# A change to a kernel

A Trainium2 kernel in Tile for eight cores. Each change is traced through the code before it is run; then its result is given, and at the end why.

## The inputs

From the reference program:

~~~python
D_MODEL = 1024
BATCH = 1
SEQ = 512
DEPTH = 1
GRID_W = 64
CTX_LEN = 256
EPS = 1e-6
GLA_HEADS = 4
GLA_DK = D_MODEL // 2 // GLA_HEADS
GLA_DV = D_MODEL // GLA_HEADS
GLA_QK = GLA_HEADS * GLA_DK
GLA_V = GLA_HEADS * GLA_DV
GLA_RANK = 16
GLA_TAU = 16.0
GLA_CHUNK = 64
SSM_INNER = 2 * D_MODEL
SSM_HEADDIM = 64
SSM_HEADS = SSM_INNER // SSM_HEADDIM
SSM_GROUPS = 4
SSM_HPG = SSM_HEADS // SSM_GROUPS
SSM_STATE = 128
SSM_BC = SSM_GROUPS * SSM_STATE
SSM_CONV = 4
CONV_LEFT = 2
SSM_CONV_DIM = SSM_INNER + 2 * SSM_BC
SSM_CHUNK = 128
D_FF = ((8 * D_MODEL // 3 + 255) // 256) * 256
IN_WIDTHS = (GLA_QK, GLA_QK, GLA_V, GLA_V, GLA_RANK, GLA_RANK,
             SSM_INNER, SSM_INNER, SSM_BC, SSM_BC, SSM_HEADS, SSM_HEADS,
             D_MODEL, D_MODEL)
D_IN = sum(IN_WIDTHS)
kernel_name = "hybrid_gla_ssd_prefix_dit"
_first_inputs = setup_float32
_narrow_inputs = setup_float32
~~~

The reference program's inputs, by name, type and shape, before any split over the cores:

~~~text
x: bfloat16 [1, 512, 1024]
c: bfloat16 [1, 1024]
ctx: bfloat16 [1, 256, 1024]
c_ctx: bfloat16 [1024]
w_ada: bfloat16 [1, 1024, 6144]
b_ada: bfloat16 [1, 6144]
norm1_w: bfloat16 [1, 1024]
w_in: bfloat16 [1, 1024, 10336]
gla_up_f: bfloat16 [1, 16, 512]
gla_bias_f: bfloat16 [1, 512]
gla_up_b: bfloat16 [1, 16, 512]
gla_bias_b: bfloat16 [1, 512]
gla_norm_w: bfloat16 [1, 256]
conv_w: bfloat16 [1, 4, 3072]
conv_b: bfloat16 [1, 3072]
dt_bias_f: bfloat16 [1, 32]
dt_bias_b: bfloat16 [1, 32]
a_log_f: bfloat16 [1, 32]
a_log_b: bfloat16 [1, 32]
d_skip: bfloat16 [1, 32]
ssm_norm_w: bfloat16 [1, 2048]
w_pa: bfloat16 [1, 1024, 1024]
w_pb: bfloat16 [1, 2048, 1024]
w_out: bfloat16 [1, 1024, 1024]
norm2_w: bfloat16 [1, 1024]
w_gate: bfloat16 [1, 1024, 2816]
w_up: bfloat16 [1, 1024, 2816]
w_down: bfloat16 [1, 2816, 1024]
final_norm_w: bfloat16 [1024]
~~~

## The kernel

This version passes the check below. Parts that the changes do not touch are left out, as marked.

~~~python
import numpy as np
import ml_dtypes
import concourse.bass as bass
from concourse import mybir
ALL = ("core_a", "core_b", "hbm")
PAIR = ("core_a", "core_b")
BF = mybir.dt.bfloat16
F32 = mybir.dt.float32
AF = mybir.ActivationFunctionType
OP = mybir.AluOpType
EPS = 1e-6
NL = 7
def input_shard_spec():
    return {
        "ctx": (None, ALL, None), "norm2_w": (None, ALL), "final_norm_w": (ALL,),
        "gla_up_f": (None, None, PAIR), "gla_up_b": (None, None, PAIR),
        "gla_bias_f": (None, PAIR), "gla_bias_b": (None, PAIR),
        "gla_norm_w": (None, "hbm"),
        "dt_bias_f": (None, ALL), "dt_bias_b": (None, ALL),
        "a_log_f": (None, ALL), "a_log_b": (None, ALL),
        "d_skip": (None, ALL), "ssm_norm_w": (None, ALL),
        "w_pa": (None, None, ALL), "w_pb": (None, ALL, None), "w_out": (None, None, ALL),
        "w_gate": (None, None, ALL), "w_up": (None, None, ALL), "w_down": (None, ALL, None),
    }
def _consts():
# ... lines 26 to 33 left out
    for l in range(NL):
        L = 1 << l
# ... lines 36 to 49 left out
def kernel(tc, ins, outs):
    nc = tc.nc
    out = outs[0]
    RG = [list(range(8))]
# ... lines 54 to 61 left out
    def after(inst, d_):
        dep(inst.ins, d_.ins)
    def dep(a, b):
        tc.add_manual_dep(a, b.name, mybir.DependencyInfo(mybir.DependencyClass.Sync, mybir.DependencyReason.DATA), reason="order")
    with tc.sbuf_pool(name="sb", bufs=1) as sb, tc.psum_pool(name="ps", bufs=1) as psp:
        def T(shape, dt, name, tag=None, bufs=1):
            return sb.tile(shape, dt, name=name, tag=tag or name, bufs=bufs)
        def PS(shape=(128, 512), dt=F32, tag="g", bufs=None):
            bufs = {"g": 3, "pj": 2, "acc": 2, "x": 1}[tag]
            return psp.tile(list(shape), dt, name=tag, tag=tag, bufs=bufs)
        streams = []
        def stream():
            streams.append(f"st{len(streams)}")
            return streams[-1]
        def allgather(dst, src, ready=None):
            with tc.collective(replica_groups=RG, shared_outs=[dst], sems=1, stream=stream()) as cc:
                (recv,) = cc.sems
                if ready is not None:
                    dep(cc.barrier_signals[0], ready.ins)
                inc = cc.remote_dma_broadcast_einops(dst, src, remote_sem=recv, repeat="R p f -> S p R f")
                cc.wait_inc(recv, inc, acquire=[dst])
        def alltoall(dst, src):
            with tc.collective(replica_groups=RG, shared_outs=[dst], sems=1, stream=stream()) as cc:
                (recv,) = cc.sems
                inc = cc.remote_dma_broadcast_einops(dst, src, remote_sem=recv, rearrange="R p S f -> S p R f")
                cc.wait_inc(recv, inc, acquire=[dst])
# ... lines 88 to 112 left out
        for nm, wd in (("q", 512), ("k", 512), ("v", 1024), ("r", 1024), ("lr", 32), ("z", 2048), ("xs", 2048),
                       ("B", 512), ("C", 512), ("dtf", 32), ("dtb", 32), ("ga", 1024), ("gb", 1024)):
# ... lines 115 to 117 left out
        WCOL = {}
        Wt = []
        for gi, grp in enumerate(((("lr", 32), ("dtf", 4), ("dtb", 4), ("v", 128), ("k", 128), ("q", 128), ("xs", 256), ("B", 128), ("C", 128)),
# ... lines 121 to 125 left out
            Wt.append(T([128, 8, o], BF, f"W{gi}"))
        def ldw(nm, mul):
            c0, wd, gi = WCOL[nm]
            src = win[:, :, offs[nm]:offs[nm] + wd] if mul is None else win[:, :, bass.ds(mul * wd + offs[nm], wd)]
            return nc.sync.dma_start(out=Wt[gi][:, :, c0:c0 + wd], in_=src)
        def wc(nm, k, a=0, b=None):
            c0, wd, gi = WCOL[nm]
            return Wt[gi][:, k, c0 + a:c0 + (wd if b is None else b)]
# ... lines 134 to 164 left out
        xnE = xnEf[:].bitcast(BF)[:, :, 0:768].rearrange("p r (k t) -> p r k t", t=96)
# ... lines 166 to 171 left out
        vA = T([128, 69], F32, "vA")
        nc.vector.tensor_copy(vA[:], vps[:])
        def sdma(**kw):
            i_ = nc.sync.dma_start(**kw)
            after(i_, adacopy)
            return i_
# ... lines 178 to 185 left out
        for (t_, nf, nb) in ((dtb, "dt_bias_f", "dt_bias_b"), (alg, "a_log_f", "a_log_b")):
# ... lines 187 to 213 left out
        AB = T([128, 2, 2, 8], F32, "AB")
# ... lines 215 to 219 left out
        hT = T([128, 8, 768], BF, "hT")
# ... lines 221 to 231 left out
        wpa = T([128, 8, 128], BF, "wpa")
# ... lines 233 to 238 left out
        sdma(out=wout[:], in_=ins["w_out"][0].rearrange("(k p) n -> p k n", p=128))
        def proj(nm, a, b, t0, n, rows=128):
            p = PS((rows, n), tag="pj")
            for k in range(8):
                nc.tensor.matmul(p[:], lhsT=wc(nm, k, a, b), rhs=hT[:, k, t0:t0 + n], start=(k == 0), stop=(k == 7))
            return p
# ... lines 245 to 258 left out
        G = T([128, 6, 256], BF, "G")
# ... lines 260 to 340 left out
        for i in (4, 5, 0, 1, 2, 3):
            KO = T([128, 256], BF, f"KO{i}", tag="KO", bufs=2)
# ... lines 343 to 362 left out
        Qin = T([128, 4, 2, 128], BF, "Qin")
        oT = PS(tag="acc")
        for i in range(4):
            E = T([128, 16, 128], BF, f"E{i}", tag="E", bufs=2)
            for ch in range(4):
                p = PS()
                pa_ = p[:]
                for d in range(2):
                    for l in (2 * ch, 2 * ch + 1):
                        o_ = (l - 2 * ch) * 256
                        if l < NL:
                            L = 1 << l
# ... lines 375 to 384 left out
            KQ = T([128, 14, 128], BF, f"KQ{i}", tag="KQ", bufs=2)
# ... lines 386 to 393 left out
            for hb, sl_ in ((0, (0, 1, 2)), (1, (3, 4, 5))):
                p = PS((128, 3, 128))
                for n_, l in enumerate(sl_):
                    if l == 5:
                        nc.tensor.matmul(p[:, n_, :], lhsT=kT[:, i * 128:(i + 1) * 128], rhs=qT[:, i * 128:(i + 1) * 128], start=True, stop=True)
                    else:
                        nc.tensor.matmul(p[:, n_, :], lhsT=KQ[:, 2 * l, :], rhs=KQ[:, 2 * l + 1, :], start=True, stop=True, skip_group_check=True)
                    if l == 4:
                        for L, lv in ((32, 5), (64, 6)):
                            for a in range(0, 128, L):
                                b = a + L if (a // L) % 2 == 0 else a - L
                                nc.tensor.matmul(p[a:a + L, n_, b:b + L], lhsT=KQ[:, 2 * lv, a:a + L], rhs=KQ[:, 2 * lv + 1, b:b + L], start=True, stop=True, skip_group_check=True)
                nc.vector.tensor_tensor(out=attm[:, hb * 3:hb * 3 + 3, :], in0=p[:], in1=gmask[:, hb * 3:hb * 3 + 3, :], op=OP.mult)
            for l in range(6):
                nc.tensor.matmul(oT[:, i * 128:(i + 1) * 128], lhsT=vtok[:, i, :], rhs=attm[:, l, :], start=(l == 0 and i == 0), stop=False, skip_group_check=True)
        for d, order in ((0, (0, 1, 2, 3)), (1, (3, 2, 1, 0))):
            cur = Sg0[:, d, :]
            for n_, i in enumerate(order):
                Sg[d][i] = cur
                if n_ < 3:
                    p = PS((128, 128))
                    nc.tensor.matmul(p[:], lhsT=Kd[:, i, d * 128:(d + 1) * 128], rhs=vtok[:, i, :], start=True, stop=True)
                    nxt = T([128, 128], BF, f"gSb{d}{i}")
                    nc.vector.scalar_tensor_tensor(out=nxt[:], in0=cur, scalar=dec[:, i, d:d + 1], in1=p[:], op0=OP.mult, op1=OP.add)
                    cur = nxt[:]
        for i in range(4):
            sl = slice(i * 128, (i + 1) * 128)
            nc.tensor.matmul(oT[:, sl], lhsT=Sg[0][i], rhs=Qin[:, i, 0, :], start=False, stop=False, skip_group_check=True)
            nc.tensor.matmul(oT[:, sl], lhsT=Sg[1][i], rhs=Qin[:, i, 1, :], start=False, stop=True, skip_group_check=True)
        Wd = []
        for i in range(4):
            D = T([128, 2, 4, 128], BF, f"D{i}", tag="R", bufs=3)
            Es = T([128, 2, 4, 128], BF, f"Es{i}", tag="Es", bufs=2)
            for d, mk, lm in ((0, mLE, mGT), (1, mGE, mLT)):
                if d == 0:
                    nc.vector.tensor_tensor(out=D[:, d, :, :], in0=mk.unsqueeze(1).to_broadcast([128, 4, 128]),
                                            in1=dt[:, i, 0:4].unsqueeze(2).to_broadcast([128, 4, 128]), op=OP.mult)
                else:
                    for e in range(4):
                        nc.scalar.mul(D[:, d, e, :], mk, dt[:, i, 4 * d + e:4 * d + e + 1])
                p = PS(tag="x")
                nc.tensor.matmul(p[:], lhsT=lm, rhs=D[:, d, :, :], start=True, stop=True)
                for e in range(4):
                    eslast = nc.scalar.activation(Es[:, d, e, :], p[:, e * 128:(e + 1) * 128], AF.Exp, scale=nAexp[:, 4 * d + e:4 * d + e + 1])
            nc.vector.tensor_tensor(out=D[:], in0=D[:], in1=Es[:], op=OP.mult)
            W = T([128, 4, 128], BF, f"W{i}", tag=f"Wd{i}")
            nc.vector.tensor_tensor(out=W[:], in0=D[:, 0, :, :], in1=D[:, 1, :, :], op=OP.add)
            Wd.append(W)
        cdiag = T([128, 16, 128], BF, "cdiag")
        ddiag = T([128, 2, 128], BF, "ddiag")
        def mkdiag(ct):
            for j in range(4):
                nc.vector.tensor_scalar(out=cdiag[:, ct * 4 + j, :], in0=ident, scalar1=vB[:, 4 + 4 * ct + j:5 + 4 * ct + j], scalar2=None, op0=OP.mult)
        uT = T([128, 4, 768], BF, "uT")
        xcT = T([128, 4, 768], BF, "xcT")
        def cproj(ct):
            nm, a = (("xs", 0), ("xs", 128), ("B", 0), ("C", 0))[ct]
            p = proj(nm, a, a + 128, 0, 512)
            nc.vector.tensor_copy(uT[:, ct, 0:512], p[:])
            if ct < 3:
                p = proj(nm, a, a + 128, 512, 256)
                nc.vector.tensor_copy(uT[:, ct, 512:768], p[:])
        def conv(ct):
            mkdiag(ct)
            parts = [(0, 512, 64)] + ([(512, 256, 256)] if ct < 3 else [])
            for (t0, n, w) in parts:
                p = PS((128, n), tag="pj")
                pv = p[:].rearrange("p (r t) -> p r t", t=w)
                uv = uT[:, ct, t0:t0 + n].rearrange("p (r t) -> p r t", t=w)
                for idx, j in enumerate((2, 0, 1, 3)):
                    d = j - 2
                    lo, hi = max(0, -d), min(w, w - d)
                    nc.tensor.matmul(pv[:, :, lo:hi], lhsT=cdiag[:, ct * 4 + j, :], rhs=uv[:, :, lo + d:hi + d],
                                     start=(idx == 0), stop=(idx == 3), skip_group_check=True)
                si = nc.scalar.activation(xcT[:, ct, t0:t0 + n], p[:], AF.Silu, bias=vB[:, ct:ct + 1])
                after(si, elast)
                after(si, eslast)
# ... lines 471 to 479 left out
        ada2E = T([128, 8, 4], F32, "ada2E")
        allgather(ada2E[:], ada2[:])
        cst3 = T([128, 3], BF, "cst3")
        for n_, v_ in enumerate((256, 512, 1024)):
            nc.vector.memset(cst3[:, n_:n_ + 1], 1.0 / v_)
        for h in range(2):
            nc.vector.tensor_scalar(out=wpb[:, h, :], in0=wpb[:, h, :], scalar1=vA[:, 64 + h:65 + h], scalar2=None, op0=OP.mult)
        for j in range(2):
            nc.vector.tensor_scalar(out=ddiag[:, j, :], in0=ident, scalar1=vA[:, 67 + j:68 + j], scalar2=None, op0=OP.mult)
        wfd = T([128, 128], BF, "wfd")
        nc.vector.tensor_scalar(out=wfd[:], in0=ident, scalar1=vB[:, 21:22], scalar2=None, op0=OP.mult)
        wf = T([128, 8704], BF, "wf", tag="W0")
        wg = wf[:, 0:2816].rearrange("p (k n) -> p k n", n=352)
        wu = wf[:, 2816:5632].rearrange("p (k n) -> p k n", n=352)
        wd = wf[:, 5632:8704].rearrange("p (k n) -> p k n", n=1024)
        nc.sync.dma_start(out=wg, in_=ins["w_gate"][0].rearrange("(k p) n -> p k n", p=128))
        nc.sync.dma_start(out=wu, in_=ins["w_up"][0].rearrange("(k p) n -> p k n", p=128))
        nc.sync.dma_start(out=wd[:, 0:2, :], in_=ins["w_down"][0, 0:256, :].rearrange("(k p) n -> p k n", p=128))
        nc.sync.dma_start(out=wd[0:96, 2, :], in_=ins["w_down"][0, 256:352, :])
        for ct in range(4):
            conv(ct)
        ET = mybir.EngineType
        with tc.manual_schedule(engines={ET.PE, ET.DVE, ET.Activation}):
            fq = []
            def pump(n):
                for _ in range(n):
                    if fq:
                        fq.pop(0)()
            def qproj(nm, a, b, post):
                cell = {}
                def mk(k):
                    def f():
                        if k == 0:
                            cell["p"] = PS((128, 512), tag="pj")
                        nc.tensor.matmul(cell["p"][:], lhsT=wc(nm, k, a, b), rhs=hT[:, k, 0:512], start=(k == 0), stop=(k == 7))
                        if k == 7:
                            post(cell["p"])
                    return f
                fq.extend(mk(k) for k in range(8))
            rt = T([128, 512], BF, "rt")
            sqa = T([128, 512], BF, "sqa", tag="s1", bufs=3)
            nc.scalar.activation(sqa[:], oT[:], AF.Square)
            qproj("r", 0, 128, lambda p: nc.scalar.activation(rt[:], p[:], AF.Silu))
            zt = T([128, 2, 2, 256], BF, "zt")
            for h in range(2):
                qproj("z", h * 128, (h + 1) * 128,
                      lambda p, h=h: nc.scalar.activation(zt[:, :, h, :], p[:].rearrange("p (s t) -> p s t", s=2), AF.Silu))
            tgs = []
            for nm in ("ga", "gb"):
                t_ = T([128, 512], BF, "t" + nm)
                tgs.append(t_)
                qproj(nm, 0, 128, lambda p, t_=t_: nc.scalar.activation(t_[:], p[:], AF.Tanh, scale=0.5))
            oaPf = T([128, 260], F32, "oaP")
            oaP = oaPf[:].bitcast(BF)
            oaEf = T([128, 8, 260], F32, "oaE")
            oaE = oaEf[:].bitcast(BF)
            def oasend():
                p = PS((128, 4), tag="x")
                for i in range(4):
                    nc.tensor.matmul(p[:, i:i + 1], lhsT=sqa[:, i * 128:(i + 1) * 128], rhs=cst3[:, 0:1], start=True, stop=True)
                nc.vector.scalar_tensor_tensor(out=oaP[:, 0:512], in0=oT[:], scalar=vA[:, 66:67], in1=rt[:], op0=OP.mult, op1=OP.mult)
                nc.vector.tensor_scalar(out=oaPf[:, 256:260], in0=p[:], scalar1=EPS / 2, scalar2=None, op0=OP.add)
                allgather(oaEf[:], oaPf[:])
            xtok = T([128, 6, 256], BF, "xtok")
            Btok = T([128, 6, 128], BF, "Btok")
            def tokmaj(i):
                p = PS((128, 384), BF)
                for ct in range(3):
                    nc.tensor.transpose(p[:, ct * 128:(ct + 1) * 128], xcT[:, ct, i * 128:(i + 1) * 128], ident)
                nc.scalar.copy(xtok[:, i, :], p[:, 0:256])
                nc.scalar.copy(Btok[:, i, :], p[:, 256:384])
            def mkxd(i):
                xv = xtok[:, i, :].unsqueeze(1).to_broadcast([128, 2, 256])
                xdv = xd[:, i, :].rearrange("p (d n) -> p d n", d=2)
                nc.vector.tensor_tensor(out=xdv, in0=xdv, in1=xv, op=OP.mult)
            v4 = lambda t_: t_.rearrange("p (e q) -> p e q", q=64)
            Ss = [[None] * 4, [None] * 4]
            cur = [None, None]
            def scan(d, i):
                p = PS((128, 256))
                nc.tensor.matmul(p[:], lhsT=Btok[:, i, :], rhs=xd[:, i, d * 256:(d + 1) * 256], start=True, stop=True)
                sc[d, i] = p
            sc = {}
            s2s = {}
            def sdec(d, i):
                s2 = s2s[d, i] = T([128, 256], BF, f"sS{d}{i}", tag="sS", bufs=2)
                if d == 1:
                    nc.vector.tensor_tensor(out=v4(s2[:]), in0=v4(cur[d][:]), in1=esb[:, i, 4 * d:4 * d + 4].unsqueeze(2).to_broadcast([128, 4, 64]), op=OP.mult)
                else:
                    for e in range(4):
                        nc.scalar.activation(s2[:, e * 64:(e + 1) * 64], cur[d][:, e * 64:(e + 1) * 64], AF.Copy, scale=es[:, i, 8 + e:9 + e])
            def sadd(d, i):
                nx = i + 1 if d == 0 else i - 1
                cur[d] = T([128, 256], BF, f"sSb{d}{nx}")
                nc.vector.tensor_tensor(out=cur[d][:], in0=s2s[d, i][:], in1=sc[d, i][:], op=OP.add)
                Ss[d][nx] = cur[d]
            Ms = [None] * 4
            def mkM(i):
                Ms[i] = T([128, 4, 128], BF, f"M{i}")
                nc.vector.tensor_tensor(out=Ms[i][:], in0=Wd[i][:], in1=cb[:, i, :].unsqueeze(1).to_broadcast([128, 4, 128]), op=OP.mult)
            yTs = [None, None]
            def ylocal(s):
                yT = yTs[s] = PS((128, 2, 256), tag="acc")
                for h in range(2):
                    nc.tensor.matmul(yT[:, h, :], lhsT=ddiag[:, h, :], rhs=xcT[:, h, s * 256:(s + 1) * 256], start=(h == 0), stop=False, skip_group_check=True)
                for h in range(2):
                    for j in range(2):
                        i = 2 * s + j
                        for e2 in range(2):
                            e = 2 * h + e2
                            nc.tensor.matmul(yT[64 * e2:64 * e2 + 64, h, j * 128:(j + 1) * 128], lhsT=xtok[:, i, e * 64:e * 64 + 64],
                                             rhs=Ms[i][:, e, :], start=False, stop=False, skip_group_check=True)
            yis = {}
            pis = {}
            def yinter(s, d):
                pi = PS((128, 2, 256))
                for h in range(2):
                    for j in range(2):
                        i = 2 * s + j
                        nc.tensor.matmul(pi[:, h, j * 128:(j + 1) * 128], lhsT=Ss[d][i][:, h * 128:(h + 1) * 128], rhs=xcT[:, 3, i * 128:(i + 1) * 128], start=True, stop=True)
                pis[s, d] = pi
            def ymul(s, d):
                pi = pis[s, d]
                yi = yis[s, d] = T([128, 2, 256], BF, f"yi{s}{d}", tag="s3", bufs=2)
                nc.vector.tensor_tensor(out=yi[:], in0=pi[:], in1=ecL[s, d][:], op=OP.mult)
            def yacc(s, d, last):
                nc.tensor.matmul(yTs[s][:], lhsT=ident, rhs=yis[s, d][:], start=False, stop=last, skip_group_check=True)
            o1s = [None, None]
            sqs = [None, None]
            obE = [None, None]
            obSE = [None, None]
            def gate_z(s):
                o1 = o1s[s] = T([128, 2, 256], BF, f"ob1{s}", tag="ob1", bufs=2)
                nc.vector.tensor_tensor(out=o1[:], in0=yTs[s][:], in1=zt[:, s, :, :], op=OP.mult)
                sqs[s] = T([128, 2, 256], BF, f"sqb{s}", tag="s1", bufs=3)
                nc.scalar.activation(sqs[s][:], o1[:], AF.Square)
            def bstat(s):
                p = PS((128, 2), tag="x")
                for j in range(2):
                    for h in range(2):
                        nc.tensor.matmul(p[:, j:j + 1], lhsT=sqs[s][:, h, j * 128:(j + 1) * 128], rhs=cst3[:, 1:2], start=(h == 0), stop=(h == 1))
                obS = T([128, 2], F32, f"obS{s}")
                nc.vector.tensor_scalar(out=obS[:], in0=p[:], scalar1=EPS / 2, scalar2=None, op0=OP.add)
                obSE[s] = T([128, 8, 2], F32, f"obSE{s}")
                allgather(obSE[s][:], obS[:])
            def bpart(s):
                pb = T([128, 8, 2, 128], BF, f"pb{s}", tag="KQ", bufs=2)
                for j in range(2):
                    for q in range(2):
                        p = PS(tag="pj")
                        for h in range(2):
                            nc.tensor.matmul(p[:], lhsT=o1s[s][:, h, j * 128:(j + 1) * 128], rhs=wpb[:, h, q * 512:(q + 1) * 512], start=(h == 0), stop=(h == 1))
                        pv = p[:].rearrange("p (r f) -> p r f", f=128)
                        if q:
                            nc.vector.tensor_copy(pb[:, 4:8, j, :], pv)
                        else:
                            nc.scalar.copy(pb[:, 0:4, j, :], pv)
                        if j == 0 and q == 1:
                            bstat(s)
                obE[s] = T([128, 8, 256], BF, f"obE{s}", tag=("xnE" if s == 0 else "wfb"))
                alltoall(obE[s][:], pb[:].rearrange("p r j f -> p r (j f)"))
            pows = []
            rsaL = [None, None]
            def rsa_add(s):
                ms = rsaL[s] = T([128, 2, 4], F32, f"rsa{s}")
                sta = oaEf[:, :, 256 + 2 * s:258 + 2 * s].rearrange("p (g s) i -> p s i g", s=2)
                nc.vector.tensor_tensor(out=ms[:], in0=sta[:, 0, :, :], in1=sta[:, 1, :, :], op=OP.add)
                for j in range(2):
                    pows.append(nc.gpsimd.tensor_tensor(out=ms[:, j, :], in0=ms[:, j, :], in1=mh[:, 0:4], op=OP.pow))
            rsbL = [None, None]
            def rsb_add(s):
                ms = rsbL[s] = T([128, 2, 4], F32, f"rsb{s}")
                stb = obSE[s][:].rearrange("p (g s) i -> p s i g", s=2)
                nc.vector.tensor_tensor(out=ms[:], in0=stb[:, 0, :, :], in1=stb[:, 1, :, :], op=OP.add)
                for j in range(2):
                    pows.append(nc.gpsimd.tensor_tensor(out=ms[:, j, :], in0=ms[:, j, :], in1=mh[:, 0:4], op=OP.pow))
            dgb = [[], []]
            def mkdgb(s, j):
                dg_ = T([128, 4, 128], BF, f"dgb{s}{j}", tag="attm", bufs=3)
                for g in range(4):
                    if g % 2:
                        nc.vector.tensor_scalar(out=dg_[:, g, :], in0=ident, scalar1=rsbL[s][:, j, g:g + 1], scalar2=None, op0=OP.mult)
                    else:
                        nc.scalar.activation(dg_[:, g, :], ident, AF.Copy, scale=rsbL[s][:, j, g:g + 1])
                dgb[s].append(dg_)
            Ys = {}
            def aside(i):
                p = PS((128, 4, 128))
                for g in range(4):
                    for k in range(2):
                        nc.tensor.matmul(p[:, g, :], lhsT=oaE[:, 2 * g + k, i * 128:(i + 1) * 128], rhs=wpa[:, 2 * g + k, :], start=(k == 0), stop=(k == 1))
                rs = rsaL[i // 2][:, i % 2, :]
                Y = Ys[i] = T([128, 4, 128], BF, f"Y{i}", tag="Y", bufs=2)
                if i % 2:
                    nc.vector.tensor_tensor(out=Y[:], in0=p[:], in1=rs.unsqueeze(2).to_broadcast([128, 4, 128]), op=OP.mult)
                else:
                    for g in range(4):
                        nc.scalar.activation(Y[:, g, :], p[:, g, :], AF.Copy, scale=rs[:, g:g + 1])
            cellA = {}
            def aacc(i):
                if "p" not in cellA:
                    cellA["p"] = PS((128, 512), tag="acc")
                for g in range(4):
                    nc.tensor.matmul(cellA["p"][:, i * 128:(i + 1) * 128], lhsT=Ys[i][:, g, :], rhs=ident, start=(g == 0), stop=(g == 3))
            yaGs = [None, None]
            def yag(s):
                yaGs[s] = T([128, 256], F32, f"yaG{s}", tag="yaG", bufs=2)
                nc.vector.scalar_tensor_tensor(out=yaGs[s][:], in0=tgs[0][:, s * 256:(s + 1) * 256], scalar=1.0, in1=cellA["p"][:, s * 256:(s + 1) * 256], op0=OP.add, op1=OP.mult)
            mgE = [None, None]
            def bsum(s):
                ybT = PS((128, 256), tag="pj")
                for j in range(2):
                    for r_ in range(8):
                        nc.tensor.matmul(ybT[:, j * 128:(j + 1) * 128], lhsT=obE[s][:, r_, j * 128:(j + 1) * 128], rhs=dgb[s][j][:, r_ // 2, :], start=(r_ == 0), stop=(r_ == 7))
                yb = T([128, 256], F32, f"yb{s}", tag="yb", bufs=2)
                nc.vector.scalar_tensor_tensor(out=yb[:], in0=tgs[1][:, s * 256:(s + 1) * 256], scalar=1.0, in1=ybT[:], op0=OP.add, op1=OP.mult)
                mg = T([128, 256], BF, f"mg{s}")
                nc.vector.tensor_tensor(out=mg[:], in0=yb[:], in1=yaGs[s][:], op=OP.add)
                mgE[s] = T([128, 8, 256], BF, f"mgE{s}", tag="E", bufs=2)
                allgather(mgE[s][:], mg[:])
            h1 = T([128, 512], F32, "h1")
            uE = [None, None]
            uPs = [None, None]
            sqh = [None, None]
            xT = T([128, 512], BF, "xT", tag="kT")
            def wouts(s):
                sl = slice(s * 256, (s + 1) * 256)
                pm = PS((128, 256))
                for k in range(8):
                    nc.tensor.matmul(pm[:], lhsT=wout[:, k, :], rhs=mgE[s][:, k, :], start=(k == 0), stop=(k == 7))
                nc.vector.scalar_tensor_tensor(out=h1[:, sl], in0=pm[:], scalar=g1h[:], in1=xT[:, sl], op0=OP.mult, op1=OP.add)
                sqh[s] = T([128, 256], BF, f"sqh{s}", tag="s1", bufs=3)
                nc.scalar.activation(sqh[s][:], h1[:, sl], AF.Square)
                uPs[s] = T([128, 130], F32, f"uP{s}")
                nc.vector.tensor_scalar(out=uPs[s][:].bitcast(BF)[:, 0:256], in0=h1[:, sl], scalar1=A2[:], scalar2=None, op0=OP.mult)
            def ustat(s):
                p = PS((128, 2), tag="x")
                for j in range(2):
                    nc.tensor.matmul(p[:, j:j + 1], lhsT=sqh[s][:, j * 128:(j + 1) * 128], rhs=cst3[:, 2:3], start=True, stop=True)
                nc.vector.tensor_scalar(out=uPs[s][:, 128:130], in0=p[:], scalar1=EPS / 8, scalar2=None, op0=OP.add)
                uE[s] = T([128, 8, 130], F32, f"uE{s}", tag=("uT" if s == 0 else "cdiag"))
                allgather(uE[s][:], uPs[s][:])
            FC = ((0, 128), (128, 256), (256, 352))
            fb = T([128, 6], F32, "fb")
            def mkfb():
                p = PS((128, 6), tag="x")
                for wi, wt in enumerate((wg, wu)):
                    for ci, (a, b) in enumerate(FC):
                        for k in range(8):
                            nc.tensor.matmul(p[0:b - a, wi * 3 + ci:wi * 3 + ci + 1], lhsT=wt[:, k, a:b], rhs=sh2b[:, k:k + 1], start=(k == 0), stop=(k == 7))
                for wi in range(2):
                    nc.vector.tensor_copy(fb[:, 3 * wi:3 * wi + 2], p[:, 3 * wi:3 * wi + 2])
                    nc.vector.tensor_copy(fb[0:96, 3 * wi + 2:3 * wi + 3], p[0:96, 3 * wi + 2:3 * wi + 3])
# ... lines 733 to 735 left out
            def ms_add(s):
                ms = msL[s] = T([128, 2], F32, f"msh{s}")
                nc.vector.tensor_reduce(out=ms[:], in_=uE[s][:, :, 128:130].rearrange("p r i -> p i r"), axis=mybir.AxisListType.X, op=OP.add)
                nc.gpsimd.tensor_tensor(out=ms[:], in0=ms[:], in1=mh[:, 0:2], op=OP.pow)
            def mkdg(s):
                dg = dgL[s] = T([128, 2, 128], BF, f"dg{s}")
                for j in range(2):
                    nc.vector.tensor_scalar(out=dg[:, j, :], in0=ident, scalar1=msL[s][:, j:j + 1], scalar2=None, op0=OP.mult)
            def mkrsh(s):
                p = PS((128, 256), tag="x")
                nc.tensor.matmul(p[:], lhsT=ones, rhs=dgL[s][:], start=True, stop=True)
                rshL[s] = T([128, 256], BF, f"rsh{s}")
                nc.vector.tensor_copy(rshL[s][:], p[:])
            acts = [None, None]
            pus = {}
            def upmm(s, ci, which):
                a, b = FC[ci]
                n = b - a
                p = pus[s, ci, which] = PS((128, 256), tag=("g" if which == 0 else "acc" if ci == 2 else "pj"))
                for k in range(8):
                    nc.tensor.matmul(p[0:n, :], lhsT=(wg, wu)[which][:, k, a:b], rhs=uE[s][:].bitcast(BF)[:, k, 0:256], start=(k == 0), stop=(k == 7))
            def upact(s, ci):
                a, b = FC[ci]
                n = b - a
                if ci == 0:
                    acts[s] = T([128, 3, 256], BF, f"act{s}", tag=("Kd" if s == 0 else "ktok"))
                act, rsh = acts[s], rshL[s]
                gt_ = T([128, 256], F32, f"gt{s}{ci}", tag="s2", bufs=2)
                nc.vector.tensor_tensor(out=gt_[0:n, :], in0=pus[s, ci, 0][0:n, :], in1=rsh[0:n, :], op=OP.mult)
                sg = T([128, 256], BF, f"sg{s}{ci}", tag="s3", bufs=2)
                nc.scalar.activation(sg[0:n, :], gt_[0:n, :], AF.Silu, bias=fb[0:n, ci:ci + 1])
                ut_ = T([128, 256], BF, f"ut{s}{ci}", tag="s1", bufs=3)
                nc.vector.tensor_tensor(out=ut_[0:n, :], in0=pus[s, ci, 1][0:n, :], in1=rsh[0:n, :], op=OP.mult)
                nc.vector.scalar_tensor_tensor(out=act[0:n, ci, :], in0=ut_[0:n, :], scalar=fb[0:n, 3 + ci:4 + ci], in1=sg[0:n, :], op0=OP.add, op1=OP.mult)
            dnE = [None, None]
            def down(s):
                dn = T([128, 8, 256], BF, f"dn{s}", tag=("hT" if s == 0 else "wfb"))
                for q2 in range(4):
                    p = PS((128, 2, 256), tag=("acc" if q2 == 3 else "g"))
                    for t2 in range(2):
                        ft = 2 * q2 + t2
                        for ci, (a, b) in enumerate(FC):
                            n = b - a
                            nc.tensor.matmul(p[:, t2, :], lhsT=wd[0:n, ci, ft * 128:(ft + 1) * 128], rhs=acts[s][0:n, ci, :], start=(ci == 0), stop=(ci == 2))
# ... lines 780 to 782 left out
                    elif q2 % 2:
                        nc.scalar.copy(dn[:, 2 * q2:2 * q2 + 2, :], p[:])
                    else:
                        nc.vector.tensor_copy(dn[:, 2 * q2:2 * q2 + 2, :], p[:])
                dnE[s] = T([128, 8, 256], BF, f"dnE{s}", tag=("xnE" if s == 0 else "uT"))
                alltoall(dnE[s][:], dn[:])
            fsum = [None, None]
            def finsum(s):
                p = fsum[s] = PS((128, 256), tag="pj")
                for r_ in range(8):
                    nc.tensor.matmul(p[:], lhsT=ident, rhs=dnE[s][:, r_, :], start=(r_ == 0), stop=(r_ == 7))
            finEL = [None, None]
            def finsend(s):
                sl = slice(s * 256, (s + 1) * 256)
                hf = T([128, 256], BF, f"hf{s}")
                nc.vector.scalar_tensor_tensor(out=hf[:], in0=fsum[s][:], scalar=adaO[:, 3:4], in1=h1[:, sl], op0=OP.mult, op1=OP.add)
                p = PS((128, 2, 128))
                for j in range(2):
# ... lines 801 to 804 left out
                for j in range(2):
                    nc.tensor.matmul(p2[:, j:j + 1], lhsT=sqf[:, j * 128:(j + 1) * 128], rhs=cst3[:, 2:3], start=True, stop=True)
                finPf = T([128, 130], F32, f"finP{s}")
                finP = finPf[:].bitcast(BF)
                nc.vector.tensor_copy(finP[:, 0:256].rearrange("p (j n) -> p j n", j=2), p[:])
                nc.vector.tensor_scalar(out=finPf[:, 128:130], in0=p2[:], scalar1=EPS / 8, scalar2=None, op0=OP.add)
                finEL[s] = T([128, 8, 130], F32, f"finE{s}", tag="KQ", bufs=2)
                allgather(finEL[s][:], finPf[:], pows[-1])
            def finout(s):
                finE = finEL[s][:].bitcast(BF)
                fs = T([128, 2], F32, f"fs{s}")
                nc.vector.tensor_reduce(out=fs[:], in_=finEL[s][:, :, 128:130].rearrange("p r i -> p i r"), axis=mybir.AxisListType.X, op=OP.add)
                nc.gpsimd.tensor_tensor(out=fs[:], in0=fs[:], in1=mh[:, 0:2], op=OP.pow)
                for j in range(2):
                    i = 2 * s + j
                    ov = T([128, 1024], BF, f"ov{i}", tag="R", bufs=3)
                    ovv = ov[:].rearrange("p (r n) -> p r n", n=128)
                    nc.vector.tensor_scalar(out=ovv, in0=finE[:, :, j * 128:(j + 1) * 128], scalar1=fs[:, j:j + 1], scalar2=None, op0=OP.mult)
                    nc.sync.dma_start(out=out[0, i * 128:(i + 1) * 128, :], in_=ov[:])
            tokmaj(4)
            tokmaj(5)
            tokmaj(3)
            mkxd(4)
            mkxd(5)
            mkxd(3)
            pump(8)
            tokmaj(2)
            Sp = PS()
            for i in (4, 5):
                nc.tensor.matmul(Sp[:], lhsT=Btok[:, i, :], rhs=xd[:, i, :], start=(i == 4), stop=(i == 5))
            for d, i in ((1, 3), (0, 0)):
                cur[d] = T([128, 256], BF, f"sSb{d}{i}")
                nc.scalar.copy(cur[d][:], Sp[:, d * 256:(d + 1) * 256])
                Ss[d][i] = cur[d]
            scan(1, 3)
            oasend()
            mkxd(2)
            sdec(1, 3)
            tokmaj(1)
            sadd(1, 3)
            pump(3)
            tokmaj(0)
            mkxd(1)
            sdec(1, 2)
            scan(1, 2)
            cbp = PS((128, 4, 128))
            for i in range(4):
                nc.tensor.matmul(cbp[:, i, :], lhsT=xcT[:, 2, i * 128:(i + 1) * 128], rhs=xcT[:, 3, i * 128:(i + 1) * 128], start=True, stop=True)
            cb = T([128, 4, 128], BF, "cb")
            nc.scalar.copy(cb[:], cbp[:])
            sadd(1, 2)
            mkxd(0)
            sdec(1, 1)
            scan(1, 1)
            pump(3)
            mkM(0)
            sadd(1, 1)
            scan(0, 0)
            sdec(0, 0)
            mkM(1)
            sadd(0, 0)
            pump(2)
            yinter(0, 1)
            ymul(0, 1)
            ylocal(0)
            yinter(0, 0)
            ymul(0, 0)
            rsa_add(0)
            pump(8)
            yacc(0, 1, False)
            yacc(0, 0, True)
            pump(8)
            gate_z(0)
            mkM(2)
            bpart(0)
            aside(0)
            aside(1)
            scan(0, 1)
            sdec(0, 1)
            sadd(0, 1)
            mkM(3)
            pump(8)
            aacc(0)
            aacc(1)
            yag(0)
            rsb_add(0)
            mkdgb(0, 0)
            mkdgb(0, 1)
            ylocal(1)
            yinter(1, 1)
            scan(0, 2)
            bsum(0)
            sdec(0, 2)
            sadd(0, 2)
            ymul(1, 1)
            yinter(1, 0)
            ymul(1, 0)
            yacc(1, 1, False)
            yacc(1, 0, True)
            p = PS((128, 512), BF, tag="x")
            for i in range(4):
                nc.tensor.transpose(p[:, i * 128:(i + 1) * 128], xcol[:, i, :], ident)
            gate_z(1)
            nc.vector.tensor_copy(xT[:], p[:])
            ad = T([128, 4, 8], F32, "ad")
            nc.vector.tensor_tensor(out=ad[:].rearrange("p j k -> p (j k)"), in0=ada2E[:].rearrange("p r b -> p (r b)"), in1=vA[:, 16:48], op=OP.add)
            adm = T([128, 4, 8], F32, "adm")
            nc.vector.tensor_tensor(out=adm[:], in0=ad[:], in1=hot[:].unsqueeze(1).to_broadcast([128, 4, 8]), op=OP.mult)
            adaO = T([128, 4], F32, "adaO")
            nc.vector.tensor_reduce(out=adaO[:], in_=adm[:], axis=mybir.AxisListType.X, op=OP.add)
            sh2b = T([128, 8], BF, "sh2b")
            nc.vector.tensor_copy(sh2b[:], ad[:, 1, :])
            A2 = T([128, 1], F32, "A2")
            nc.vector.scalar_tensor_tensor(out=A2[:], in0=adaO[:, 2:3], scalar=1.0, in1=vB[:, 20:21], op0=OP.add, op1=OP.mult)
            g1h = T([128, 1], F32, "g1h")
            nc.vector.tensor_scalar(out=g1h[:], in0=adaO[:, 0:1], scalar1=0.5, scalar2=None, op0=OP.mult)
            rsa_add(1)
            aside(2)
            aside(3)
            wouts(0)
            bpart(1)
            ustat(0)
            aacc(2)
            aacc(3)
            yag(1)
            mkfb()
            rsb_add(1)
            mkdgb(1, 0)
            mkdgb(1, 1)
            ms_add(0)
            upmm(0, 0, 0)
            upmm(0, 0, 1)
            bsum(1)
            mkdg(0)
            mkrsh(0)
            upact(0, 0)
            upmm(0, 1, 0)
            upmm(0, 1, 1)
            upact(0, 1)
            wouts(1)
            upmm(0, 2, 0)
            ustat(1)
            upmm(0, 2, 1)
            upact(0, 2)
            ms_add(1)
            mkdg(1)
            down(0)
            upmm(1, 0, 0)
            mkrsh(1)
            upmm(1, 0, 1)
            upact(1, 0)
            upmm(1, 1, 0)
# ... lines 957 to 969 left out
~~~

## The check

Each version is built for the chip and then run in the instruction-level simulator with its race detector on. The run must end, and the outputs must be finite and agree with the reference within bounds. A version can fail by a data race, a semaphore race, a deadlock, NaN or inf, wrong values, a read of memory that it has not written, or a refusal by the build. The simulator fills memory that was never written with NaN and refuses most reads of bytes that still belong to an earlier tile. Tile gives a tile its slot at its first write; tiles of one tag take their slots in the order in which the code first writes them, while other ready work may be reordered; a deadlock over slots is found when the kernel is built.

## Change 1, to the kernel above

~~~diff
--- before.py
+++ after.py
@@ -505,41 +505,48 @@
                 for _ in range(n):
                     if fq:
                         fq.pop(0)()
-            def qproj(nm, a, b, post):
+            def qproj(nm, a, b, post, s):
                 cell = {}
                 def mk(k):
                     def f():
                         if k == 0:
-                            cell["p"] = PS((128, 512), tag="pj")
-                        nc.tensor.matmul(cell["p"][:], lhsT=wc(nm, k, a, b), rhs=hT[:, k, 0:512], start=(k == 0), stop=(k == 7))
+                            cell["p"] = PS((128, 256), tag="pj")
+                        nc.tensor.matmul(cell["p"][:], lhsT=wc(nm, k, a, b), rhs=hT[:, k, s * 256:(s + 1) * 256], start=(k == 0), stop=(k == 7))
                         if k == 7:
                             post(cell["p"])
                     return f
                 fq.extend(mk(k) for k in range(8))
             rt = T([128, 512], BF, "rt")
+            zt = T([128, 2, 2, 256], BF, "zt")
+            tgs = [T([128, 512], BF, "tga"), T([128, 512], BF, "tgb")]
+            hs = lambda s: slice(s * 256, (s + 1) * 256)
+            def q_r(s):
+                qproj("r", 0, 128, lambda p: nc.scalar.activation(rt[:, hs(s)], p[:], AF.Silu), s)
+            def q_z(s):
+                for h in range(2):
+                    qproj("z", h * 128, (h + 1) * 128, lambda p, h=h: nc.scalar.activation(zt[:, s, h, :], p[:], AF.Silu), s)
+            def q_g(s):
+                for n_, nm in enumerate(("ga", "gb")):
+                    qproj(nm, 0, 128, lambda p, n_=n_: nc.scalar.activation(tgs[n_][:, hs(s)], p[:], AF.Tanh, scale=0.5), s)
             sqa = T([128, 512], BF, "sqa", tag="s1", bufs=3)
             nc.scalar.activation(sqa[:], oT[:], AF.Square)
-            qproj("r", 0, 128, lambda p: nc.scalar.activation(rt[:], p[:], AF.Silu))
-            zt = T([128, 2, 2, 256], BF, "zt")
-            for h in range(2):
-                qproj("z", h * 128, (h + 1) * 128,
-                      lambda p, h=h: nc.scalar.activation(zt[:, :, h, :], p[:].rearrange("p (s t) -> p s t", s=2), AF.Silu))
-            tgs = []
-            for nm in ("ga", "gb"):
-                t_ = T([128, 512], BF, "t" + nm)
-                tgs.append(t_)
-                qproj(nm, 0, 128, lambda p, t_=t_: nc.scalar.activation(t_[:], p[:], AF.Tanh, scale=0.5))
-            oaPf = T([128, 260], F32, "oaP")
-            oaP = oaPf[:].bitcast(BF)
-            oaEf = T([128, 8, 260], F32, "oaE")
-            oaE = oaEf[:].bitcast(BF)
-            def oasend():
-                p = PS((128, 4), tag="x")
-                for i in range(4):
-                    nc.tensor.matmul(p[:, i:i + 1], lhsT=sqa[:, i * 128:(i + 1) * 128], rhs=cst3[:, 0:1], start=True, stop=True)
-                nc.vector.scalar_tensor_tensor(out=oaP[:, 0:512], in0=oT[:], scalar=vA[:, 66:67], in1=rt[:], op0=OP.mult, op1=OP.mult)
-                nc.vector.tensor_scalar(out=oaPf[:, 256:260], in0=p[:], scalar1=EPS / 2, scalar2=None, op0=OP.add)
-                allgather(oaEf[:], oaPf[:])
+            oTh = T([128, 256], F32, "oTh", tag="Qin")
+            nc.vector.tensor_scalar(out=oTh[:], in0=oT[:, 256:512], scalar1=vA[:, 66:67], scalar2=None, op0=OP.mult)
+            for q_, s_ in ((q_r, 0), (q_z, 0), (q_g, 0), (q_z, 1), (q_r, 1), (q_g, 1)):
+                q_(s_)
+            oaL = [None, None]
+            def oasend(s):
+                oaPf = T([128, 130], F32, f"oaP{s}")
+                p = PS((128, 2), tag="x")
+                for i in range(2):
+                    nc.tensor.matmul(p[:, i:i + 1], lhsT=sqa[:, (2 * s + i) * 128:(2 * s + i + 1) * 128], rhs=cst3[:, 0:1], start=True, stop=True)
+                if s == 1:
+                    nc.vector.tensor_tensor(out=oaPf[:].bitcast(BF)[:, 0:256], in0=oTh[:], in1=rt[:, hs(s)], op=OP.mult)
+                else:
+                    nc.vector.scalar_tensor_tensor(out=oaPf[:].bitcast(BF)[:, 0:256], in0=oT[:, hs(s)], scalar=vA[:, 66:67], in1=rt[:, hs(s)], op0=OP.mult, op1=OP.mult)
+                nc.vector.tensor_scalar(out=oaPf[:, 128:130], in0=p[:], scalar1=EPS / 2, scalar2=None, op0=OP.add)
+                oaL[s] = T([128, 8, 130], F32, f"oaE{s}")
+                allgather(oaL[s][:], oaPf[:])
             xtok = T([128, 6, 256], BF, "xtok")
             Btok = T([128, 6, 128], BF, "Btok")
             def tokmaj(i):
@@ -626,7 +633,7 @@
                 pb = T([128, 8, 2, 128], BF, f"pb{s}", tag="KQ", bufs=2)
                 for j in range(2):
                     for q in range(2):
-                        p = PS(tag="pj")
+                        p = PS(tag=("g" if q else "pj"))
                         for h in range(2):
                             nc.tensor.matmul(p[:], lhsT=o1s[s][:, h, j * 128:(j + 1) * 128], rhs=wpb[:, h, q * 512:(q + 1) * 512], start=(h == 0), stop=(h == 1))
                         pv = p[:].rearrange("p (r f) -> p r f", f=128)
@@ -642,7 +649,7 @@
             rsaL = [None, None]
             def rsa_add(s):
                 ms = rsaL[s] = T([128, 2, 4], F32, f"rsa{s}")
-                sta = oaEf[:, :, 256 + 2 * s:258 + 2 * s].rearrange("p (g s) i -> p s i g", s=2)
+                sta = oaL[s][:, :, 128:130].rearrange("p (g s) i -> p s i g", s=2)
                 nc.vector.tensor_tensor(out=ms[:], in0=sta[:, 0, :, :], in1=sta[:, 1, :, :], op=OP.add)
                 for j in range(2):
                     pows.append(nc.gpsimd.tensor_tensor(out=ms[:, j, :], in0=ms[:, j, :], in1=mh[:, 0:4], op=OP.pow))
@@ -667,7 +674,7 @@
                 p = PS((128, 4, 128))
                 for g in range(4):
                     for k in range(2):
-                        nc.tensor.matmul(p[:, g, :], lhsT=oaE[:, 2 * g + k, i * 128:(i + 1) * 128], rhs=wpa[:, 2 * g + k, :], start=(k == 0), stop=(k == 1))
+                        nc.tensor.matmul(p[:, g, :], lhsT=oaL[i // 2][:].bitcast(BF)[:, 2 * g + k, (i % 2) * 128:(i % 2 + 1) * 128], rhs=wpa[:, 2 * g + k, :], start=(k == 0), stop=(k == 1))
                 rs = rsaL[i // 2][:, i % 2, :]
                 Y = Ys[i] = T([128, 4, 128], BF, f"Y{i}", tag="Y", bufs=2)
                 if i % 2:
@@ -697,7 +704,7 @@
                 nc.vector.tensor_tensor(out=mg[:], in0=yb[:], in1=yaGs[s][:], op=OP.add)
                 mgE[s] = T([128, 8, 256], BF, f"mgE{s}", tag="E", bufs=2)
                 allgather(mgE[s][:], mg[:])
-            h1 = T([128, 512], F32, "h1")
+            h1 = T([128, 512], F32, "h1", tag="G")
             uE = [None, None]
             uPs = [None, None]
             sqh = [None, None]
@@ -837,12 +844,12 @@
                 nc.scalar.copy(cur[d][:], Sp[:, d * 256:(d + 1) * 256])
                 Ss[d][i] = cur[d]
             scan(1, 3)
-            oasend()
             mkxd(2)
             sdec(1, 3)
             tokmaj(1)
             sadd(1, 3)
-            pump(3)
+            oasend(0)
+            pump(4)
             tokmaj(0)
             mkxd(1)
             sdec(1, 2)
@@ -856,55 +863,59 @@
             mkxd(0)
             sdec(1, 1)
             scan(1, 1)
-            pump(3)
+            pump(4)
             mkM(0)
             sadd(1, 1)
             scan(0, 0)
             sdec(0, 0)
             mkM(1)
             sadd(0, 0)
-            pump(2)
+            pump(8)
             yinter(0, 1)
             ymul(0, 1)
             ylocal(0)
             yinter(0, 0)
             ymul(0, 0)
+            yacc(0, 1, False)
+            pump(4)
+            yacc(0, 0, True)
+            gate_z(0)
             rsa_add(0)
-            pump(8)
-            yacc(0, 1, False)
-            yacc(0, 0, True)
-            pump(8)
-            gate_z(0)
             mkM(2)
+            pump(4)
             bpart(0)
             aside(0)
             aside(1)
+            mkM(3)
+            pump(8)
+            rsb_add(0)
+            aacc(0)
+            aacc(1)
             scan(0, 1)
             sdec(0, 1)
             sadd(0, 1)
-            mkM(3)
-            pump(8)
-            aacc(0)
-            aacc(1)
-            yag(0)
-            rsb_add(0)
-            mkdgb(0, 0)
-            mkdgb(0, 1)
             ylocal(1)
             yinter(1, 1)
+            mkdgb(0, 0)
+            yag(0)
+            mkdgb(0, 1)
+            pump(8)
+            bsum(0)
             scan(0, 2)
-            bsum(0)
             sdec(0, 2)
             sadd(0, 2)
             ymul(1, 1)
+            pump(8)
             yinter(1, 0)
             ymul(1, 0)
             yacc(1, 1, False)
             yacc(1, 0, True)
+            gate_z(1)
+            pump(8)
+            oasend(1)
             p = PS((128, 512), BF, tag="x")
             for i in range(4):
                 nc.tensor.transpose(p[:, i * 128:(i + 1) * 128], xcol[:, i, :], ident)
-            gate_z(1)
             nc.vector.tensor_copy(xT[:], p[:])
             ad = T([128, 4, 8], F32, "ad")
             nc.vector.tensor_tensor(out=ad[:].rearrange("p j k -> p (j k)"), in0=ada2E[:].rearrange("p r b -> p (r b)"), in1=vA[:, 16:48], op=OP.add)
@@ -918,26 +929,28 @@
             nc.vector.scalar_tensor_tensor(out=A2[:], in0=adaO[:, 2:3], scalar=1.0, in1=vB[:, 20:21], op0=OP.add, op1=OP.mult)
             g1h = T([128, 1], F32, "g1h")
             nc.vector.tensor_scalar(out=g1h[:], in0=adaO[:, 0:1], scalar1=0.5, scalar2=None, op0=OP.mult)
-            rsa_add(1)
-            aside(2)
-            aside(3)
             wouts(0)
             bpart(1)
             ustat(0)
+            pump(8)
+            mkfb()
+            rsa_add(1)
+            pump(8)
+            aside(2)
+            aside(3)
+            rsb_add(1)
             aacc(2)
             aacc(3)
             yag(1)
-            mkfb()
-            rsb_add(1)
             mkdgb(1, 0)
             mkdgb(1, 1)
             ms_add(0)
             upmm(0, 0, 0)
+            mkdg(0)
             upmm(0, 0, 1)
-            bsum(1)
-            mkdg(0)
             mkrsh(0)
             upact(0, 0)
+            bsum(1)
             upmm(0, 1, 0)
             upmm(0, 1, 1)
             upact(0, 1)
~~~

### Trace

1. Hunks in diff order.
 - `qproj` takes `s`; its "pj" tile becomes (128,256) and it reads `hT[:, k, s*256:(s+1)*256]`.
 - `q_r`, `q_z`, `q_g` queue half-width work for `rt`, `zt`, `tgs`.
 - `oTh` (F32, 256 columns) is new on tag "Qin".
 - `oasend(s)` sends two gathers into `oaL[s]`, with "x" tiles of 2 columns and buffers `oaP0/1`, `oaE0/1`.
 - `bpart` takes "g" for q=1.
 - `rsa_add` and `aside` index `oaL`.
 - `h1` moves to tag "G".
 - The main sequence and its pump counts are reordered.

2. Does each consumer follow the projection it needs? Queue entries: r0 1-8, z0 9-24, ga0 25-32, gb0 33-40, z1 41-56, r1 57-64, ga1 65-72, gb1 73-80. The pumps sum as 8, 12, 16, 24, 28, 32, 40, 48, 56, 64, 72, 80.
 - `oasend(0)` comes at 8, with `rt[:,0:256]` written.
 - `gate_z(0)` comes at 28, and `zt[:,0]` needs 24.
 - `yag(0)` comes at 40 and needs 32; `bsum(0)` at 48 needs 40.
 - `gate_z(1)` comes at 56 and needs exactly 56; `oasend(1)` at 64 needs exactly 64.
 - `yag(1)` and `bsum(1)` come at 80.
 The smallest margin is zero entries, but every producer comes first, and the last entry is popped. No half is read unwritten.

3. Do the closures bind correctly? `s` is a parameter of each `q_z(s)` call, `h=h` and `n_=n_` are defaults, and `cell` is fresh per `qproj`. For z1, h=1 the post writes `zt[:, 1, 1, :]`, 256 elements from a 256-wide `p`. Shapes agree.

4. Tag "pj" holds 2 slots. A projection is left open by a pump at counts 12 and 28. Between 12 and 16 come `tokmaj(0)`, `scan(1,2)`, `cbp` and `scan(1,1)`, all on "g". Between 28 and 32 come `yacc`, `gate_z(0)`, `rsa_add(0)` and `mkM(2)`, which take no "pj". In `bpart` each "pj" tile is copied out by `nc.scalar.copy`. `upmm(0,0,1)` is released by `upact(0,0)`, now ahead of `bsum(1)`. No allocation waits for a later reader.

5. Tag "g" holds 3. `scan(1,3)` stays live across `tokmaj(1)`: two live. `scan(1,2)` is live with `cbp`: two. `yinter(1,1)` stays live until `ymul(1,1)`, with `scan(0,2)` beside it: two, and `scan(0,2)` is freed by `sadd(0,2)`. `bpart(0)`'s new "g" tile enters after both `ymul`s of s=0; `bpart(1)`'s enters after `wouts(0)` has put `pm` into `h1`. Three slots suffice.

6. Tag "acc" holds 2: `oT`, then `yTs[0]`, then `cellA`, then `yTs[1]`. Could the late `oasend(1)` keep `oT` alive past `aacc(0)`? Its s==1 branch reads `in0=oTh[:]`, not `oT`. The last readers of `oT` are the Square, the `oTh` write and `oasend(0)`, all ahead of `aacc(0)`. `yTs[1]` reuses the bank of `yTs[0]`, whose last reader is `gate_z(0)`, ahead of `ylocal(1)`. That potential slot cycle is closed by `oTh`.

7. Tag "x" holds 1: `oasend(0)`, `bstat(0)`, `oasend(1)`, the `xcol` transposes, `bstat(1)`, `ustat(0)`, `mkfb`, `mkrsh(0)`. Each is read by its own DVE lines before the next tile's first write. `oasend(1)` issues its `tensor_scalar` read before the transposes are written, so that slot is free in order.

8. Is `oTh` safe on "Qin"? Qin is 4*2*128*2 = 2048 B, `oTh` 1024 B. Printed reads of `Qin` are the matmuls into `oT`, and `oTh` is computed from finished `oT`. It is read only by `oasend(1)`, and nothing printed takes that tag later. The operation is a VectorE read of fp32 PSUM with a [128,1] SBUF scalar, which is legal. The `sqa` Square also reads the bank of `oT`, from ScalarE; the PSUM page of the Trainium skill says that two engines on one bank and quadrant collide, even read against read. Tile's bank tracking serialises same-bank pairs of two engines within a tensor, so the pair is ordered.

9. Tag "s1" holds 3, and `sqa` now lives until `oasend(1)`. `sqb0` and `sqb1` take the other two, so at `gate_z(1)` all three can be occupied with none wanted. `sqh0` first appears in `wouts(0)`, after the `sqa` matmuls of `oasend(1)`; `sqb0` was done at `bstat(0)`. It is exactly enough at its tightest point, without a wait on later work.

10. `h1` on "G": 2048 B in a 3072 B slot. The printed manual block has no read of `G`; its uses lie in parts left out (260-340 follow its creation), so no claim is made about them beyond that. `h1` is first written in `wouts(0)`, very late. In SBUF size, the two `oaE` tiles total 2*8*130*4 = 8320 B, equal to the old 8*260*4; `oaP` likewise 1040 B. `h1` frees its own 2048 B, so space does not grow.

11. Does the gather layout match its readers? `oaPf` has 130 F32: bf16 columns 0:256 fill words 0-127, and stats are in 128:130. `aside` views the tile as bf16 and slices `(i % 2) * 128`, giving 0:128 and 128:256; `rsa_add` reads 128:130. For i=3: `oaL[1]`, columns 128:256, stat j=1. The (g s) pairs are kept. For s=1, `sqa` blocks 2 and 3 feed the two stats. `oTh` carries the factor `vA[:, 66:67]`, so both branches compute the same product.

12. Is the scan order still sound? `yinter(0,0)` uses `Ss[0][1]` from `sadd(0,0)`; `yinter(1,0)` uses `Ss[0][2]` and `[3]` from `sadd(0,1)` and `sadd(0,2)`; `ylocal(1)` uses `Ms[2]` and `Ms[3]`. All come earlier. "Y" with 2 slots: `aacc(0)` and `aacc(1)` precede `aside(2)`. "attm": `bsum(0)` precedes `mkdgb(1,0)`.

13. Could the added collective race or hang? Each has its own stream, every core traces the same order, and `oaE0/1` have no earlier tenant under those tags. `pows[-1]` is still the second pow of `rsb_add(1)`. `rsa_add(1)` follows `oasend(1)`, and `mkfb` follows `sh2b`. The builder's limit on streams is not shown; the addition is one.

14. Weighing: the riskiest access is the late half of `oT` and its "acc" bank, closed by `in0=oTh[:]` in `oasend(1)`. The residual doubt lies with unseen uses of `G` and with the extra collective. The forecast is a pass.

Verdict before the run: it passes the check (chance of passing: 87 in 100).

### Result

The version passed the check.

## Why change 1 passed

A near version deadlocked:

~~~text
concourse.bass_interp.DeadlockException: Deadlock detected!
Tile acc_1340 (needed by I-1341, InstMatmult from kernel.py::586) is waiting for a slot of tag 'acc' (without tag= or offset=, a tile's tag is its name) of pool 'ps' (bufs=2); all of that tag's slots are held by acc_1322, acc_535.
Tile dnE0_1842 (needed by I-1844, InstRemoteDMABroadcastHostgenTriggerAnt from kernel.py::84) is waiting for a slot of tag 'xnE' of pool 'sb' (bufs=1); all of that tag's slots are held by obE0_1275.
If the tiles on a line above must be live at the same time, raise bufs= for their tag or give some of them another tag.
[cut]
~~~

From that version to this one:

~~~diff
--- before.py
+++ after.py
@@ -531,4 +531,6 @@
             sqa = T([128, 512], BF, "sqa", tag="s1", bufs=3)
             nc.scalar.activation(sqa[:], oT[:], AF.Square)
+            oTh = T([128, 256], F32, "oTh", tag="Qin")
+            nc.vector.tensor_scalar(out=oTh[:], in0=oT[:, 256:512], scalar1=vA[:, 66:67], scalar2=None, op0=OP.mult)
             for q_, s_ in ((q_r, 0), (q_z, 0), (q_g, 0), (q_z, 1), (q_r, 1), (q_g, 1)):
                 q_(s_)
@@ -539,5 +541,8 @@
                 for i in range(2):
                     nc.tensor.matmul(p[:, i:i + 1], lhsT=sqa[:, (2 * s + i) * 128:(2 * s + i + 1) * 128], rhs=cst3[:, 0:1], start=True, stop=True)
-                nc.vector.scalar_tensor_tensor(out=oaPf[:].bitcast(BF)[:, 0:256], in0=oT[:, hs(s)], scalar=vA[:, 66:67], in1=rt[:, hs(s)], op0=OP.mult, op1=OP.mult)
+                if s == 1:
+                    nc.vector.tensor_tensor(out=oaPf[:].bitcast(BF)[:, 0:256], in0=oTh[:], in1=rt[:, hs(s)], op=OP.mult)
+                else:
+                    nc.vector.scalar_tensor_tensor(out=oaPf[:].bitcast(BF)[:, 0:256], in0=oT[:, hs(s)], scalar=vA[:, 66:67], in1=rt[:, hs(s)], op0=OP.mult, op1=OP.mult)
                 nc.vector.tensor_scalar(out=oaPf[:, 128:130], in0=p[:], scalar1=EPS / 2, scalar2=None, op0=OP.add)
                 oaL[s] = T([128, 8, 130], F32, f"oaE{s}")
@@ -700,5 +705,5 @@
                 mgE[s] = T([128, 8, 256], BF, f"mgE{s}", tag="E", bufs=2)
                 allgather(mgE[s][:], mg[:])
-            h1 = T([128, 512], F32, "h1")
+            h1 = T([128, 512], F32, "h1", tag="G")
             uE = [None, None]
             uPs = [None, None]
~~~

The weak point is tag "acc", whose `bufs` entry is 2. Splitting `oasend` moves its second half behind `gate_z(1)`, while `aacc(0)` and `ylocal(1)` each want an "acc" tile earlier.

In the near version `oasend(1)` still read `in0=oT[:, hs(s)]`. The message says `acc_1340` waited while `acc_1322` and `acc_535` held both slots. The message prints no such names, but counted from the hunk headers line 586 of that version is the first matmul of `ylocal`. So `acc_1340` is `yTs[1]`, and the holders are the two other "acc" tiles still to be read: `acc_535` is `oT` and `acc_1322` is `cellA["p"]`.

`cellA["p"]` is needed until `yag(1)`, and `oT` until `oasend(1)`. That call is traced after `gate_z(1)`, which needs `yTs[1]`, and `tc.manual_schedule` makes PE, DVE and Activation issue in the order written, so none can move. The `dnE0`/`obE0` line is likely a consequence: `bsum(0)`, which reads `obE[0]`, is traced after `ylocal(1)`.

Here `oTh` copies the scaled late half of `oT` before the queue is filled, and the `s == 1` branch reads `in0=oTh[:]`. The last `oT` reader is then `oasend(0)`, early, so two slots suffice. `oTh` takes tag "Qin", whose printed readers are the matmuls into `oT`, and 1024 B fit the 2048 B slot. The remaining hunk only gives `h1` another SBUF tag and does not touch "acc".

The deciding rule is that a tile keeps its slot until all its accesses are done; the message shows the held slots but does not word the rule. The simulator pass settles nothing about the chip (not run).

The trace in hindsight. The forecast was right. Step 6 decided it: `in0=oTh[:]` frees `oT` before `aacc(0)`, and the near version's deadlock names that tag.

Step 9 is false in "It is exactly enough at its tightest point": on tag "s1" at most two tiles are needed at once (`sqa` with `sqb0`, `sqa` with `sqb1`, `sqb1` with `sqh0`), so one of three slots is spare.

Step 6's "reuses the bank of `yTs[0]`" is a guess, as slot choice is not printed; the argument needs only that `oT` and `yTs[0]` have both given up their slots before `ylocal(1)`, since `cellA["p"]` still holds one of the two then. The pump sums of step 2 recount correctly, 8 to 80.

Step 10 left the unseen uses of `G` open and step 13 the stream limit; the pass settles both for the check.

To carry over. When a consumer of a PSUM tile is split and one half is moved later, list every tile of that tag first written in between and check that the slots suffice until the late half has read, or that it reads a copy.
